# A change to a kernel

A Trainium2 kernel in raw Bass. Each change is traced through the code before it is run; then its result is given, and at the end why.

## The inputs

From the reference program:

~~~python
D_MODEL = 1024
BATCH = 1
SEQ = 512
DEPTH = 2
GRID_W = 64
CTX_LEN = 256
EPS = 1e-6
ATTN_Q_BLOCK = 128
NA_HEADS = 4
NA_HEAD_DIM = 64
NA_WIN_H = 8
NA_WIN_W = 16
NA_WIDTH = NA_HEADS * NA_HEAD_DIM
MLA_HEADS = 4
MLA_Q_RANK = 256
MLA_KV_RANK = 128
MLA_NOPE_DIM = 64
MLA_ROPE_DIM = 32
MLA_V_DIM = 64
MLA_WIDTH = MLA_HEADS * MLA_V_DIM
ROPE_THETA = 10000.0
GLA_HEADS = 4
GLA_DK = 64
GLA_DV = 128
GLA_KW = GLA_HEADS * GLA_DK
GLA_VW = GLA_HEADS * GLA_DV
GLA_GATE_RANK = 16
GLA_TAU = 16.0
GLA_CHUNK = 64
N_BRANCH = 3
N_EXPERTS = 16
EXPERT_FF = 1024
EC_CAPACITY = 2
IN_SIZES = (NA_WIDTH, NA_WIDTH, NA_WIDTH,
            MLA_Q_RANK, MLA_KV_RANK, MLA_ROPE_DIM,
            GLA_KW, GLA_KW, GLA_VW, GLA_GATE_RANK, GLA_GATE_RANK, GLA_VW,
            D_MODEL, D_MODEL, D_MODEL)
D_IN = sum(IN_SIZES)
kernel_name = 'hybrid_na_mla_gla_ec_diffusion_block'
_drawn_inputs = setup_inputs
def setup_inputs(seed: int = 0) -> dict:
    key = jax.random.key(seed)
    ks = iter(jax.random.split(key, 32))
    def nrm(shape, std):
        return jax.random.normal(next(ks), shape, jnp.float32) * std
    def gain(shape):
        return 1.0 + nrm(shape, 0.02)
    D = D_MODEL
    return {
        'x': nrm((BATCH, SEQ, D), 1.0),
        'c': nrm((BATCH, D), 1.0),
        'ctx': nrm((BATCH, CTX_LEN, D), 1.0),
        'c_ctx': nrm((D,), 1.0),
        'ada_w': nrm((DEPTH, D, 6 * D), 0.5 * D ** -0.5),
        'ada_b': nrm((DEPTH, 6 * D), 0.01),
        'norm1': gain((DEPTH, D)),
        'norm2': gain((DEPTH, D)),
        'w_in': nrm((DEPTH, D, D_IN), D ** -0.5),
        'na_rpb': nrm((DEPTH, NA_HEADS, 2 * NA_WIN_H - 1, 2 * NA_WIN_W - 1), 0.1),
        'mla_q_norm': gain((DEPTH, MLA_Q_RANK)),
        'mla_w_uq': nrm((DEPTH, MLA_Q_RANK, MLA_HEADS * (MLA_NOPE_DIM + MLA_ROPE_DIM)), MLA_Q_RANK ** -0.5),
        'mla_kv_norm': gain((DEPTH, MLA_KV_RANK)),
        'mla_w_ukv': nrm((DEPTH, MLA_KV_RANK, MLA_HEADS * (MLA_NOPE_DIM + MLA_V_DIM)), MLA_KV_RANK ** -0.5),
        'gla_w_af': nrm((DEPTH, GLA_GATE_RANK, GLA_KW), GLA_GATE_RANK ** -0.5),
        'gla_b_af': 1.0 + nrm((DEPTH, GLA_KW), 0.5),
        'gla_w_ab': nrm((DEPTH, GLA_GATE_RANK, GLA_KW), GLA_GATE_RANK ** -0.5),
        'gla_b_ab': 1.0 + nrm((DEPTH, GLA_KW), 0.5),
        'gla_o_norm': gain((DEPTH, GLA_DV)),
        'w_br_a': nrm((DEPTH, NA_WIDTH, D), NA_WIDTH ** -0.5),
        'w_br_b': nrm((DEPTH, MLA_WIDTH, D), MLA_WIDTH ** -0.5),
        'w_br_c': nrm((DEPTH, GLA_VW, D), GLA_VW ** -0.5),
        'w_out': nrm((DEPTH, D, D), D ** -0.5),
        'moe_router': nrm((DEPTH, D, N_EXPERTS), D ** -0.5),
        'moe_w_gate': nrm((DEPTH, N_EXPERTS, D, EXPERT_FF), D ** -0.5),
        'moe_w_up': nrm((DEPTH, N_EXPERTS, D, EXPERT_FF), D ** -0.5),
        'moe_w_down': nrm((DEPTH, N_EXPERTS, EXPERT_FF, D), EXPERT_FF ** -0.5),
        'final_norm': gain((D,)),
    }
def setup_inputs(seed=0):
    import zlib
    import numpy as np
    out = dict(_drawn_inputs(seed))
    spreads = {}
    factors = {'ada_b': 4.844,
     'norm1': 7.158,
     'norm2': 6.112,
     'na_rpb': 8.0,
     'mla_q_norm': 8.0,
     'mla_kv_norm': 8.0,
     'gla_o_norm': 8.0,
     'final_norm': 3.116}
    for name, (base, spread) in spreads.items():
        noise = np.random.default_rng([zlib.crc32(name.encode()), seed]).standard_normal(out[name].shape)
        drawn = base * np.exp(spread * noise) if base else spread * noise
        out[name] = __import__('jax').numpy.asarray(drawn.astype(out[name].dtype))
    for name, factor in factors.items():
        out[name] = (out[name] * factor).astype(out[name].dtype)
    return out
~~~

## The kernel

This version passes the check below. Parts that the changes do not touch are left out, as marked.

~~~python
from contextlib import ExitStack
import numpy as np
import concourse.bass as bass
from concourse import mybir
F32 = mybir.dt.float32
F32R = mybir.dt.float32r
ALU = mybir.AluOpType
ACT = mybir.ActivationFunctionType
AX_X = mybir.AxisListType.X
P = 128
D = 1024
KD = D // P
SEQ, CTX = 512, 256
TOK = SEQ + CTX
NT = TOK // P
CT = CTX // P
DEPTH = 2
# ... lines 18 to 28 left out
E = 16
CAPL, CAPC = 2 * SEQ // E, 2 * CTX // E
GE = 4
# ... lines 32 to 36 left out
PAIR_SLOTS = 8
SLOTS_OF = (PAIR_SLOTS + 3, PAIR_SLOTS + 4)
# ... lines 39 to 45 left out
PAIR_LOADS = [(j, matrix, kp) for what, j, kp in PAIR_STEPS for matrix in (("gate", "up") if what == "gu" else ("down",))]
PER_TURN = len(PAIR_LOADS)
PAIR_SEL, PAIR_NEXT_SEL, PAIR_GATHER = 9, 14, len(PAIR_STEPS) - D // P
PAIR_EARLY = 20
def pair_used(what, j):
    return PAIR_SLOTS + PAIR_LOADS.index((j, "up" if what == "gu" else "down", 3)) + 1
# ... lines 52 to 70 left out
K_ID, K_TRI, K_IOTA, K_WIN, K_COS, K_SIN, K_ONE, K_ROW = 0, 128, 384, 448, 512, 640, 768, 896
# ... lines 72 to 77 left out
def constants():
# ... lines 79 to 90 left out
    for tile in range(SEQ // P):
        tok = tile * P + np.arange(P)
        for half, pos in enumerate((tok // GRID_W, tok % GRID_W)):
# ... lines 94 to 101 left out
def hybrid_kernel(nc, a, out):
    ctx = ExitStack()
    with ctx:
# ... lines 105 to 108 left out
        def sems(name):
            return [sem(f"{name}{l}") for l in range(DEPTH)]
# ... lines 111 to 114 left out
        with (nc.sbuf_tensor("oT", [P, KD, TOK], F32) as oT, nc.sbuf_tensor("ring", [P, 2, 16 * KB], F32) as ring,
# ... lines 116 to 131 left out
        modT = [sb(f"modT{l}", [P, 48, 2]) for l in range(DEPTH)]
# ... lines 133 to 135 left out
        st = sb("st", [P, 64])
# ... lines 137 to 146 left out
        oTf = oT[:, :, :].rearrange("p a b -> p (a b)")
# ... lines 148 to 150 left out
        def carve(flat, kb, *dims):
            n = int(np.prod(dims))
            v = flat[:, int(kb * KB):int(kb * KB) + n]
            if len(dims) == 1:
                return v
            names = "abcd"[:len(dims)]
            return v.rearrange(f"p ({' '.join(names)}) -> p {' '.join(names)}",
                               **{c: d for c, d in zip(names, dims)})
        ar = arena[:, :]
# ... lines 160 to 163 left out
        ones = cst[:, K_ONE:K_ONE + P]
        xn1 = carve(ar, 0, NT, D)
        xn2 = carve(oTf, 0, NT, D)
# ... lines 167 to 170 left out
        ada_w = {"na": [carve(ar, 32, KD, 256), carve(ar, 40, KD, 256)], "mla": [carve(ar, 44, KD, 256), carve(ar, 57, KD, 256)]}
        first_w = [carve(oTf, 0, KD, 512)] + [carve(ar, 24 + 16 * i, KD, 512) for i in range(3)]
# ... lines 173 to 184 left out
        softp = [carve(oTf, 0, TOK), carve(ar, 60, TOK)]
        g_log = [carve(oTf, 3, TOK), carve(ar, 63, TOK)]
        b_cum = [carve(oTf, 6, TOK), carve(ar, 66, TOK)]
        e_pos = [carve(oTf, 9, TOK), carve(ar, 69, TOK)]
        e_neg = [carve(oTf, 12, TOK), carve(ar, 72, TOK)]
        k_end = [carve(oTf, 15, TOK), carve(ar, 75, TOK)]
        aT = carve(oTf, 18, TOK)
        scan_keep = carve(ar, 89, TOK)
        decay = sb("decay", [P, 2, 2, NCH])
        naqT, nakT = carve(oTf, 0, 2, TOK), carve(oTf, 6, 2, TOK)
# ... lines 195 to 229 left out
        aff, slot = carve(hTf, 21, NT, E), carve(hTf, 21.5, NT, E)
        p_raw = [carve(ar, 8 * i, 2, D) for i in range(PAIR_SLOTS)]
        p_raw = [p_raw + [carve(oTf, 8 * i, 2, D) for i in range(3)],
                 p_raw + [carve(x_flat, 0, 2, D), carve(oTf, 0, 2, D), carve(ar, 74, 2, D), carve(ar, 82, 2, D)]]
        def raw_pair(l, g, i):
            return p_raw[l][(g * PER_TURN + i) % SLOTS_OF[l]]
        p_hidT, p_xg = carve(ar, 64, KD, CAPL), carve(ar, 66, KD, GE, CAPL)
        c_hidT, c_xg, c_act = carve(ar, 64, KD, ROWS), carve(ar, 67, KD, GE, ROWS), carve(ar, 79, 3, 512)
        fin_row = carve(ar, 90, D)
        fin = carve(ar, 4, SEQ // P, D)
        ps = [ctx.enter_context(nc.psum_tensor(f"ps{i}", [P, 512], F32)) for i in range(8)]
        rpb_scratch = [nc.dram_tensor(f"rpb_scratch{l}", [H * 15, PADW], F32, kind="Internal").ap()
                       for l in range(DEPTH)]
# ... lines 243 to 249 stand in the diff
            return sum(ADA[n] for n in names[:names.index(stage)])
        def ada_late(stage):
            return range(ada_first(stage), ada_first(stage) + ADA[stage])
        def ada_events(stage, point, points):
            h0, n, events = ada_first(stage), ADA[stage] * KD, []
            for i in range(n * point // points, n * (point + 1) // points):
                events.append((h0 + i // KD, i % KD))
                if i >= KD and i % KD == 3:
                    events.append((h0 + i // KD - 1, None))
            if point == points - 1:
                events.append((h0 + ADA[stage] - 1, None))
            return events
        def unit_events(stage, u, place):
            u -= UNITS_AHEAD
            h = ada_first(stage) + u
            if not 0 <= u < ADA[stage]:
                return []
            return {"early": [(h, k) for k in range(KD)], "last": [(h, None)]}.get(place, [])
# ... lines 268 to 281 stand in the diff
            return pair_in[LATE_SLOTS[i - 3]], 16 * (1 + LATE_SLOTS[:i - 3].count(LATE_SLOTS[i - 3]))
        def ada_home(h):
            if h < ada_first("na"):
                return first_w[h // 2][:, :, 256 * (h % 2):256 * (h % 2) + 256]
            return ada_w["na" if h < ada_first("mla") else "mla"][h % 2]
        def chunk_parts(m):
            w = sum(width for _, width in CHUNKS[m])
            return [carve(flat, at + 8 * (m % 2), KD, w) for flat, at in ((ringf, 0), (ring_r, 16), (ring_r, 0))]
        def chunk_count(l, m):
            return 16 * (l * sum(len(c) for c in CHUNKS[m % 2::2]) + sum(len(c) for c in CHUNKS[m % 2:m + 1:2]))
        def segments(l):
            return (LAT, CX) if l < DEPTH - 1 else (LAT,)
        def q_tiles(l):
            return list(range(NT)) if l < DEPTH - 1 else list(range(CT, NT))
# ... lines 296 to 321 left out
        MIX_AT = ([("na", u, place) for u in range(24) for place in (0, 1)] + [("lat", t, place) for t in range(NT) for place in (0, 1)]
                  + [("mla", u, place) for u in range(18) for place in (0, 1)],
                  [("na", u, place) for u in range(16) for place in ((0, 1) if u % 3 == 0 else (0,))]
                  + [("lat", t, place) for t in range(1, NT - 1) for place in (0, 1)]
                  + [("mla", u, place) for u in range(14) for place in ((0, 1) if u % 3 == 0 and u < 12 else (0,))])
        def mix_half(l, stage, u, place):
            return divmod(MIX_AT[l].index((stage, u, place)), 2) if (stage, u, place) in MIX_AT[l] else None
        def mix_ended(l, stage, u):
            for place in (0, 1):
                at = mix_half(l, stage, u, place)
# ... lines 332 to 334 left out
        def mix_bank(l, stage, i):
            if stage == "lat":
# ... lines 337 to 343 left out
        def chunk_end(l, m):
            return sum(job[0] <= m for job in all_jobs(l))
# ... lines 346 to 348 left out
        def split_behind(l, n):
            chunks = [job[0] for job in all_jobs(l)]
            m = chunks[n]
            return m + 1 if m and m + 1 < len(CHUNKS) and n == chunks.index(m) + (chunks.count(m) > 2) else None
        def behind_job(l, name, i):
            if name == "gqk":
                return [("z", u) for u, at in enumerate(((2, 3, 7), (2, 3, 5))[l]) if at == i]
# ... lines 356 to 366 left out
        def first_job(l, name):
            js = projections(l)
            return sum(len(js[g]) for g in ORDER[:ORDER.index(name)])
# ... lines 370 to 377 left out
        x_kept = sem("x_kept")
        p_hi_ok, p_lo_ok = sem("p_hi_ok"), sem("p_lo_ok")
        h_hi_ok, h_raw_ok, h_lo_ok = sem("h_hi_ok"), sem("h_raw_ok"), sem("h_lo_ok")
        ada_up, ada_copied, ada_turned, ada_raw = sem("ada_up"), sem("ada_copied"), sem("ada_turned"), sem("ada_raw")
# ... lines 382 to 416 left out
        pair_in, p_used = [sem(f"pair_in{i}") for i in range(PAIR_SLOTS)] + first_and_pair_in, sem("p_used")
# ... lines 418 to 428 left out
        NJ = [sum(len(v) for v in projections(l).values()) for l in range(DEPTH)]
        NSEG = [len(segments(l)) for l in range(DEPTH)]
        NQ = [len(q_tiles(l)) for l in range(DEPTH)]
        UNITS = [H * n for n in NQ]
        NORMS = [n for l in range(DEPTH) for n in (NT, NQ[l])] + [SEQ // P]
        CTX_NORMS = [n for l in range(DEPTH) for n in (1, NSEG[l] - 1)]
# ... lines 435 to 442 left out
            return [ps[n] for n in ((0, 1, 2) if j < GE - 1 else (4, 5, 3))]
        def up_banks(j):
            return [ps[n] for n in ((3, 6, 7) if j else (0, 1, 2))]
        def gather_banks(g):
            return 2 if g else 3
        def gather_bank(g, dt):
            return ps[6 + dt % 2] if g else ps[dt % 3]
        def slot_bank(g, p):
            return 5 if g else 5 + p
        def slot_row(g, j):
            at = 3 + GE * (g % 2) + j
            return row_at[:, at:at + 1]
        def x_back(ti):
# ... lines 456 to 462 stand in the diff
            return slice(t * P, (t + 1) * P)
        def jobs_done(eng, l, name):
            n = last_job(l, name)
            eng.wait_ge(proj_act, before("proj_act", l) + (n + 1) // 2)
            eng.wait_ge(proj_dve, before("proj_dve", l) + n // 2)
        def units(l):
            return [(h, t) for pair in range(0, H, 2) for t in q_tiles(l) for h in (pair, pair + 1)]
        def order(d):
            c = list(range(CTX // C)), list(range(CTX // C, NCH))
            return c[0] + c[1] if d == 0 else c[0][::-1] + c[1][::-1]
        KV_STEPS = NCH - 1
        def before(name, l):
            if name in ATTENTION:
                return sum(ATTENTION[name](i // 2) for i in range(l))
            return sum(COUNTS[name](i) if callable(COUNTS[name]) else COUNTS[name] for i in range(l))
        ATTENTION = {n: lambda l: UNITS[l] for n in ("s_up", "s_max", "s_exp", "p_up", "p_dve", "sum_ok")}
        ATTENTION |= {"p_act": lambda l: H * (NT - CT), "p_lat": lambda l: H * (NT - CT), "o_up": lambda l: UNITS[l] // 2, "o_ok": lambda l: UNITS[l] // 2}
        TURNS = E // GE
# ... lines 481 to 513 left out
        COUNTS = {
# ... lines 515 to 525 left out
            "sel_ok": TURNS, "selT_up": lambda l: 2 * TURNS * l, "selT_ok": lambda l: 2 * TURNS * l,
            "xg_up": KD * TURNS, "xg_sum_ok": lambda l: (KD if l else KD - len(XG_DVE)) * TURNS, "p_used": PER_TURN * TURNS,
            "lg_up": 2, "gu_silu": 2 * E, "hid_ok": 2 * E, "hidT_up": 2 * E, "hidT_act": 2 * E, "ye_ok": 2 * E, "turn_own": lambda l: (2 + l) * TURNS,
            "sc_up": lambda l: 2 * (TURNS + 1) * NQ[l] * l, "x_ok": lambda l: 2 * (TURNS + 1) * NQ[l] * l,
# ... lines 530 to 539 left out
        def _(sp):
# ... lines 541 to 549 left out
            def ada_load(stage, h):
                if h >= ada_first(stage) + 2:
                    sp.wait_ge(ada_up, h - 1)
                elif stage == "na":
# ... lines 554 to 558 left out
            def late_load(h):
                c0 = 256 * (h % 24)
                sp.dma_start(late_home(h), a["ada_w"][1][:, c0:c0 + 256].rearrange("(k p) n -> p k n", p=P)).then_inc(late_there(h)[0], 16)
            def route_loads():
                for h in ada_late("route")[:3]:
                    late_load(h)
                sp.wait_ge(y_up, 2 * NQ[0])
                for h in ada_late("route")[3:10]:
                    late_load(h)
                sp.wait_ge(y_ok, 2 * NQ[0])
                late_load(ada_late("route")[10])
                for h in ada_late("route")[11:]:
                    sp.wait_ge(ada_up, h - 7)
                    late_load(h)
# ... lines 573 to 578 left out
            def chunks_and_rows(l):
# ... lines 580 to 596 left out
                for stage in ("na", "lat", "mla"):
                    for u in range(NT if stage == "lat" else UNITS[l]):
                        if l == 0 and stage != "lat" and u < ADA[stage]:
                            ada_load(stage, ada_first(stage) + u)
                        i = mix_ended(l, stage, u)
# ... lines 602 to 605 left out
            def pair_loads(l, g):
                for i, (j, matrix, kp) in enumerate(PAIR_LOADS):
                    n = g * PER_TURN + i
                    if n >= SLOTS_OF[l]:
                        sp.wait_ge(p_used, before("p_used", l) + PAIR_SLOTS + (n + 1 - SLOTS_OF[l]))
                    if l == 0 and n == PAIR_SLOTS:
                        sp.wait_ge(xn2_out, 16 * NT)
                        sp.wait_ge(lg_up, 1)
                    if l == 0 and n < PAIR_SLOTS:
                        sp.wait_ge(ada_up, ada_late("route")[3 + max(i for i, slot in enumerate(LATE_SLOTS) if slot == n)] + 1)
                    if l == 0 and n == LOADS_AHEAD:
                        sp.wait_ge(rows_in, 48)
                    if l == 0 and n == SLOTS_OF[l]:
                        for t in range(NT):
                            sp.dma_start(x_acc[t * P:(t + 1) * P, :], x_sb[:, t, :]).then_inc(x_kept, 16)
                    src = a["moe_w_" + matrix][l, bass.ds(g * GE + j, 1), kp * 256:kp * 256 + 256, :]
                    sp.dma_start(raw_pair(l, g, i), src.rearrange("e (k p) n -> p (e k) n", p=P)
                                 ).then_inc(pair_in[n % SLOTS_OF[l]], 16)
            def merge_load(l, j):
# ... lines 625 to 634 left out
                for done in mix_stored:
                    sp.wait_ge(done, before("mix_stored", l) + 8 * sum(job[3] <= j | 1 for job in mix_jobs(l)))
# ... lines 637 to 641 left out
            for l in range(DEPTH):
# ... lines 643 to 647 left out
                    x_loaded(x_in)
                else:
                    sp.dma_start(x_sb[:, CT:NT, :], x_acc[CTX:TOK, :].rearrange("(t p) d -> p t d", p=P)).then_inc(x_in, 16)
                sp.wait_ge(m_ok, before("m_ok", l) + 3 * NSEG[l] * KD)
                out_load(l, 1)
                if l == 0:
                    route_loads()
                sp.wait_ge(y_ok, before("y_ok", l) + 2 * NQ[l])
                for t in range(NT if l == 0 else 0):
                    sp.wait_ge(xn_ok, NORMS[0] + t + 1)
# ... lines 658 to 663 stand in the diff
            sp.wait_ge(stored, 16 * (SEQ // P))
        @block.gpsimd
        def _(pool):
            nc.gpsimd.memset(mst[:, :, :], 1.0)
            nc.gpsimd.memset(router[:, KD, :], 0.0).then_inc(p_used, PAIR_SLOTS)
            def rows_fetched(g):
                if g:
                    pool.wait_ge(xg_up, KD * g)
                for p in range(3):
                    pool.wait_ge(row_at_ok, 4 * g + p + 1)
# ... lines 674 to 688 left out
            for l in range(DEPTH):
# ... lines 690 to 697 left out
                for d, name in enumerate(("gla_w_af", "gla_w_ab")):
# ... lines 699 to 710 left out
                for i, (_, _, seg, j, b) in enumerate(mix_jobs(l)):
                    if 2 * i == sum(at[0] == "na" for at in MIX_AT[l]):
# ... lines 713 to 717 left out
                if l == 0:
# ... lines 719 to 721 left out
                    pool.wait_ge(x_kept, 16 * NT)
                    for g in range(TURNS):
                        rows_added(g, 0)
                        if g + 1 < TURNS:
# ... lines 726 to 728 left out
            pool.wait_ge(y_ok, before("y_ok", DEPTH))
# ... lines 730 to 732 left out
        def _(pe):
            mm, tr = nc.tensor.matmul, nc.tensor.transpose
            def modulation_products(events):
                for h, k in events:
                    alone = h >= ada_first("na")
# ... lines 738 to 743 left out
                    if k == 0:
                        pe.wait_ge(ada_zero, ada_zeroed(h))
                        if h >= 2:
                            pe.wait_ge(ada_raw, h if alone else h - 1)
                    if alone and k == 0:
                        pe.wait_ge(ada_in[h % 2], 16 * ((h - ada_first("na")) // 2 + 1))
# ... lines 750 to 766 left out
            def late_turned(h):
                pe.wait_ge(ada_copied, h + 1)
                pe.wait_ge(ada_raw, h)
# ... lines 770 to 772 left out
            def late_products(hs):
                for i, h in enumerate(hs):
                    late_product(h)
                    if i:
                        late_turned(h - 1)
                late_turned(hs[-1])
# ... lines 779 to 789 left out
            def project_step(l, name, i, k, bank):
# ... lines 791 to 799 left out
                for at, (stationary, moving) in enumerate(parts):
# ... lines 801 to 809 left out
            def mix_steps(l, stage, u, place):
                at = mix_half(l, stage, u, place)
# ... lines 812 to 816 left out
                to, cols = mix_bank(l, stage, i)[:, 0:seg.stop - seg.start], slice(c0, c0 + P)
                for k in range(KD // 2 * half, KD // 2 * (half + 1)):
                    if k == 0:
                        split_there(l, NJ[l] + i)
                        first = i == 0 or MIX_AT[l][2 * i][0] != MIX_AT[l][2 * i - 1][0]
                        if i > (0 if l == 0 or first else 1):
                            pe.wait_ge(mix_copied, before("mix_copied", l) + (i if l == 0 or first else i - 1))
                    for n, (w, h) in enumerate(((w_hi, h_hi), (w_hi, h_lo), (w_lo, h_hi))):
# ... lines 825 to 827 left out
            def norm_and_first_jobs(l):
                s, done = 2 * l, 2 * KD * l
                def turned(k):
                    if k >= 2:
                        pe.wait_ge(h_hi_ok, done + 2 * (k - 2) + 2)
                        pe.wait_ge(h_raw_ok, done + 2 * (k - 2) + 2)
                    for t in range(CT, NT):
                        last = tr(ps[2 + k % 2][:, tile(t - CT)], xn1[:, t, tile(k)], ident)
                    last.then_inc(hl_up, 1)
                    for t in range(CT):
# ... lines 838 to 844 stand in the diff
                split_there(l, 0)
                if l:
                    kept_running(ps[0], 2)
                for k in range(KD):
                    pe.wait_ge(h_lo_ok, KD * l + k + 1)
                    for n, (name, i) in enumerate((("ga", 0), ("ga", 1), ("gqk", 0), ("gqk", 1))):
                        project_step(l, name, i, k, ps[(0, 1, 6, 7)[n]])
                    if k + 2 < KD:
                        turned(k + 2)
            def kept_running(bank, n):
                for _ in range(n):
                    mm(bank[:, :], ident, cst[:, 0:512], start=True, stop=True)
            def norm_transposes(l):
                s = 2 * l + 1
                if l == 0:
                    pe.wait_ge(mod_late, 1)
                    late_products(ada_late("route")[:3])
                else:
                    kept_running(ps[6], 5)
                pe.wait_ge(xn_ok, sum(NORMS[:s + 1]))
# ... lines 865 to 890 left out
            def modulation(l):
# ... lines 892 to 896 left out
                if l == 0:
                    pe.wait_ge(silu_ok, 1)
                    modulation_products(ada_events("first", 0, 1))
                    pe.wait_ge(ada_raw, ADA["first"])
# ... lines 901 to 914 left out
            def decay_logits(l, u):
# ... lines 916 to 919 left out
                for i, seg in enumerate((LAT, CX)):
# ... lines 921 to 1000 left out
            def attention(l, i):
# ... lines 1002 to 1004 left out
                lats = [sum(1 for h, t in us[:u + 1] if t >= CT) for u in range(n)]
                def paired_scores(u):
# ... lines 1007 to 1011 left out
                    if t >= CT:
                        for e, (q, kk) in enumerate(operands):
                            mm(ps[2 * e][:, :], q, kk[:, LAT], start=True, stop=True)
                    for e, (q, kk) in enumerate(operands):
# ... lines 1016 to 1044 left out
                def values(p):
# ... lines 1046 to 1056 left out
                    for e in range(2):
                        last = mm(ps[5][64 * e:64 * e + 64, 384:512], ones[:, 0:64], sum_diag[:, e, :], start=True, stop=True)
                    last.then_inc(o_up, 1)
                stage = ("na", "mla")[i]
                for u in range(n + 2):
                    if u < n:
                        scores(u)
                    if l == 0:
                        modulation_products(unit_events(stage, u, "early"))
                    mix_steps(l, stage, u, 0)
                    if u >= 3 and u % 2:
                        values(u // 2 - 1)
                    if l == 0:
                        modulation_products(unit_events(stage, u, "last"))
                    if 1 <= u <= n:
                        turn_latent(u - 1)
                    mix_steps(l, stage, u, 1)
# ... lines 1074 to 1118 left out
            def merge(l):
                q = 0
                for j in range(KD):
                    for si, seg in enumerate(segments(l)):
                        size = seg.stop - seg.start
                        for b, kts in enumerate(BRANCH_TILES):
# ... lines 1125 to 1128 left out
                            for k in kts:
# ... lines 1130 to 1132 left out
                                for i, (w, x) in enumerate(((hi, oT_hi), (hi, oT_lo), (lo, oT_hi))):
# ... lines 1134 to 1139 left out
                for half in range(2):
                    hi, lo = out_hi_at[half], out_low(half)
                    for t in q_tiles(l):
                        if q >= 4:
                            pe.wait_ge(y_ok, before("y_ok", l) + q - 3)
                        for n, k in enumerate(range(KD) if half else OUT_K):
# ... lines 1146 to 1149 left out
                            for i, (y, w) in enumerate(((y_hi, hi), (yT_lo, hi), (y_hi, lo))):
# ... lines 1151 to 1161 left out
            def gate_row_product(l, n):
# ... lines 1163 to 1165 left out
                mm(ps[n % 2][:, :], ones, diag.rearrange("p a b -> p (a b)"), start=True, stop=True).then_inc(grow_up, 1)
            def route(l):
                if l == 0:
                    late_product(ada_late("route")[3])
# ... lines 1170 to 1174 left out
                if l == 0:
                    late_product(ada_late("route")[4])
                    late_turned(ada_late("route")[3])
                pe.wait_ge(aff_ok, before("aff_ok", l) + 1)
                for t in q_tiles(l):
                    bank, r, at = (ps[1], 0, t - CT) if t >= CT else (ps[2], 0, t)
                    last = tr(bank[r:r + E, tile(at)], aff[:, t, :], ident)
                last.then_inc(affT_up, 1)
                if l == 0:
                    for h in ada_late("route")[5:]:
                        late_product(h)
# ... lines 1186 to 1192 stand in the diff
                for t in q_tiles(l):
                    r, at = (0, t - CT) if t >= CT else (32, t)
                    last = tr(ps[3 if t >= CT else 4][:, t * E:(t + 1) * E], slotT[r:r + E, tile(at)], ident[r:r + E, r:r + E])
                last.then_inc(slot_up, 1)
            def pair_arrived(l, g, i):
                n = g * PER_TURN + i
                slot = n % SLOTS_OF[l]
                pe.wait_ge(pair_in[slot], 16 * (slot_landings(l, slot) + n // SLOTS_OF[l] + 1))
            def experts_in_groups(l):
                GATHER_AT = ((0, 1), (2, 3), (4, 5), (6, 7))
                def gate_up(g, j, first, final):
                    for kp in range(4):
# ... lines 1205 to 1208 left out
                        for kk in range(2):
                            k = 2 * kp + kk
                            for r, w in enumerate((gate[:, kk, 0:512], up[:, kk, 0:512], gate[:, kk, 512:1024])):
# ... lines 1212 to 1217 left out
                        last.then_inc(p_used, 2)
# ... lines 1219 to 1223 left out
                def down(g, j, gathers=False):
# ... lines 1225 to 1230 left out
                    for kp in range(4):
# ... lines 1232 to 1246 left out
                        last.then_inc(p_used, 1)
                def hidden_turned(g, j):
# ... lines 1249 to 1251 left out
                    for b, rows in enumerate((c_act[0:ROWS, 0, :], g_hid[0:ROWS, :])):
# ... lines 1253 to 1272 left out
                def turn(g, first, final):
                    pe.wait_ge(*scaled_by(g, KD - 2))
                    pe.wait_ge(*scaled_by(g, KD - 1))
                    gate_up(g, 0, first, final)
                    for j in range(1, GE):
                        gate_up(g, j, first, final)
# ... lines 1279 to 1282 left out
                        hidden_turned(g, j)
                    down(g, GE - 1, gathers=not final)
                slots_found(0)
                kept_running(ps[3], 6)
                for dt in range(KD):
                    gather(0, dt)
                pe.wait_ge(weights_ok, 1)
                pe.wait_ge(row_at_ok, 4)
                turn(0, True, False)
                for g in range(1, TURNS - 1):
# ... lines 1293 to 1299 stand in the diff
                def gate_up(g, n):
                    _, j, kp = PAIR_STEPS[n]
                    i = PAIR_LOADS.index((j, "gate", kp))
                    if kp == 0 and j >= 2:
                        pe.wait_ge(hid_ok, before("hid_ok", l) + g * 8 + (2 * (j - 2) + 2))
                    pair_arrived(l, g, i)
                    pair_arrived(l, g, i + 1)
                    for kk in range(2):
                        k = 2 * kp + kk
                        if kk and pair_turned_after(n) is not None:
# ... lines 1310 to 1316 left out
                    last.then_inc(p_used, 2)
                def down(g, n):
# ... lines 1319 to 1332 left out
                    last.then_inc(p_used, 1)
# ... lines 1334 to 1351 left out
                def selection_turned(g, first):
                    pe.wait_ge(sel_ok, before("sel_ok", l) + g + 1)
                    if not first:
# ... lines 1355 to 1369 left out
                def last_scatter(p, q):
                    m = p * nq + q
                    if q == 0:
                        pe.wait_ge(ye_ok, before("ye_ok", l) + (TURNS - 1) * 8 + 4 * p + 4)
                        pe.wait_ge(selT_ok, before("selT_ok", l) + (TURNS - 1) * 2 + 2)
                    if m >= 2:
                        pe.wait_ge(x_ok, before("x_ok", l) + (TURNS - 1) * nq + (m - 1))
                    t, cols = q_tiles(l)[q // 2], slice(512 * (q % 2), 512 * (q % 2) + 512)
                    mm(ps[6 + q % 2][:, :], selT_l[:, p, tile(t - CT)], ye_l[:, p, cols], start=True, stop=True).then_inc(sc_up, 1)
                def turn(g, first, final):
                    if not first:
                        pe.wait_ge(xg_sum_ok, before("xg_sum_ok", l) + g * KD + KD)
                    for n, (what, j, kp) in enumerate(PAIR_STEPS):
                        if first and n < 4:
# ... lines 1384 to 1389 left out
                        if not first and n < nq:
                            scatter(g - 1, n)
                        if n == PAIR_SEL:
                            selection_turned(g, first)
# ... lines 1394 to 1400 left out
                for g in range(1, TURNS - 1):
                    turn(g, False, False)
                turn(TURNS - 1, False, True)
                for q in range(nq):
                    last_scatter(1, q)
            for l in range(DEPTH):
# ... lines 1407 to 1419 left out
                route(l)
                if l < DEPTH - 1:
# ... lines 1422 to 1425 left out
        def _(act):
# ... lines 1427 to 1450 left out
            def mix_split(l, stage, u):
                i = mix_ended(l, stage, u)
                if i is not None and split_behind(l, NJ[l] + i) is not None:
                    chunk_high(l, split_behind(l, NJ[l] + i))
            def square(s, ti, junk):
                t = NT - NORMS[s] + ti
                do(junk[:, t - (CT if s == 2 * DEPTH else 0), :], x_sb[:, t, :], ACT.Square, accum_out=st[:, t:t + 1]).then_inc(nrm_ss, 1)
            def rooted(s, ti):
                t = NT - NORMS[s] + ti
                act.wait_ge(nrm_ms, sum(NORMS[:s]) + ti + 1)
                do(st[:, 16 + t:17 + t], st[:, 8 + t:9 + t], ACT.Sqrt).then_inc(nrm_root, 1)
            def scattered_rows_squared(l, junk):
                s = 2 * l + 2
                for ti in range(NORMS[s]):
                    if l < DEPTH - 1:
# ... lines 1466 to 1478 left out
            def modulated_high(l):
                for k in range(KD):
                    for i, (up, seg, bank) in enumerate(((hl_up, LAT, ps[2 + k % 2]), (hc_up, CX, ps[4 + k % 2]))):
                        act.wait_ge(up, KD * 2 * l + k + 1 if i == 0 else KD * sum(CTX_NORMS[:2 * l]) + k + 1)
# ... lines 1483 to 1486 left out
            def late_copied(h):
                act.wait_ge(ada_up, h + 1)
                act.wait_ge(ada_turned, h)
                do(ada_row[0:ADA_ROWS, :], late_sums(h)[0][0:ADA_ROWS, :], ACT.Copy).then_inc(ada_copied, 1)
            def late_kept(h):
                act.wait_ge(ada_turned, h + 1)
                m = 2 * (h % 24)
                do(modT[1][:, m:m + 2, :], late_sums(h)[1].rearrange("p (c s) -> p c s", s=2), ACT.Copy).then_inc(ada_raw, 1)
            def late_rows(hs):
                for h in hs:
                    late_copied(h)
                    late_kept(h - 1)
            def latents_squared(l, u):
# ... lines 1500 to 1510 left out
                if u == NT:
                    act.wait_ge(mla_ms, before("mla_ms", l) + 1)
                    do(mst[:, 2, :], mst[:, 1, :], ACT.Sqrt).then_inc(mla_root, 1)
            def attention(l, i):
# ... lines 1515 to 1517 left out
                def exps(u):
# ... lines 1519 to 1525 left out
                    if t >= CT:
                        src = s_bias[:, u % 2, :] if i == 0 else ps[2 * (u % 2)][:, :]
                        do(prob[:, u % 2, LAT], src, ACT.Exp, bias=st[:, c + 2:c + 3], accum_out=st[:, c + 3:c + 4])
                    do(prob[:, u % 2, CX], ps[2 * (u % 2) + 1][:, 0:CTX], ACT.Exp, bias=st[:, c + 2:c + 3],
                       accum_out=st[:, c + 4:c + 5]).then_inc(s_exp, 1)
                def copy(u):
                    if us[u][1] < CT:
                        return
                    act.wait_ge(p_lat, before("p_lat", idx) + sum(t >= CT for _, t in us[:u + 1]))
# ... lines 1535 to 1537 left out
                for u in range(n + 1):
# ... lines 1539 to 1542 left out
                    mix_split(l, ("na", "mla")[i], u)
                    if i == 0:
                        latents_squared(l, u)
            def grouped(l):
                def silu(g, j):
                    act.wait_ge(p_used, before("p_used", l) + g * PER_TURN + pair_used("gu", j))
# ... lines 1549 to 1554 left out
                def hidden_copied(g, j):
                    if j:
                        act.wait_ge(p_used, before("p_used", l) + g * PER_TURN + pair_used("down", j - 1))
# ... lines 1558 to 1595 left out
                for g in range(1, TURNS - 1):
                    turn(g, False)
                turn(TURNS - 1, True)
            def paired(l):
                def silu(g, j):
                    act.wait_ge(p_used, before("p_used", l) + g * PER_TURN + pair_used("gu", j))
# ... lines 1602 to 1605 left out
                def hidden_copied(g, j):
                    if j:
                        act.wait_ge(p_used, before("p_used", l) + g * PER_TURN + pair_used("down", j - 1))
# ... lines 1609 to 1619 left out
                def turn(g, final):
                    for n, (what, j, kp) in enumerate(PAIR_STEPS):
# ... lines 1622 to 1632 left out
                for g in range(1, TURNS - 1):
                    turn(g, False)
                turn(TURNS - 1, True)
            for l in range(DEPTH):
                if l == 0:
# ... lines 1638 to 1640 left out
                    act.wait_ge(p_used, PAIR_SLOTS)
# ... lines 1642 to 1649 left out
                for n, (name, i) in enumerate((("ga", 0), ("ga", 1), ("gqk", 0), ("gqk", 1))):
                    copied(l, name, i, ps[(0, 1, 6, 7)[n]])
                def softplus(u):
# ... lines 1653 to 1655 left out
                    for i, seg in enumerate((LAT, CX)):
# ... lines 1657 to 1660 left out
                    link(do(sp, sp, ACT.Exp, scale=-1.0))
                    do(sp, sp, ACT.Ln, bias=1.0).then_inc(sp_ok, 1)
                def decays(u):
# ... lines 1664 to 1666 left out
                    do(e_pos[u % 2], b_cum[u % 2], ACT.Exp, scale=1.0 / 16).then_inc(g_exp, 1)
                    do(e_neg[u % 2], b_cum[u % 2], ACT.Exp, scale=-1.0 / 16).then_inc(g_exp, 1)
# ... lines 1669 to 1694 left out
                for ti, t in enumerate(q_tiles(l)):
# ... lines 1696 to 1702 left out
                def roots(ti):
                    act.wait_ge(go_ms, before("go_ms", l) + ti + 1)
                    do(stm[:, 2, 0:H], stm[:, 1, 0:H], ACT.Sqrt).then_inc(go_root, 1)
# ... lines 1706 to 1792 left out
                for ti in range(NQ[l]):
                    act.wait_ge(y_ok, before("y_ok", l) + NQ[l] + ti + 1)
                    square(s2, ti, xn2)
                    if ti:
                        rooted(s2, ti - 1)
                    if ti < 2 * NSEG[l]:
                        gate_copied(2 * NSEG[l] + ti)
                rooted(s2, NQ[l] - 1)
                if l == 0:
                    late_copied(ada_late("route")[0])
# ... lines 1803 to 1808 stand in the diff
                act.wait_ge(aff_sh, before("aff_sh", l) + 1)
                do(aff[:, q0:NT, :], aff[:, q0:NT, :], ACT.Exp).then_inc(aff_exp, 1)
                if l == 0:
# ... lines 1812 to 1817 stand in the diff
            v = nc.vector
            own = [0]
            def link(ins):
                own[0] += 1
                ins.then_inc(dve_own, 1)
                dve.wait_ge(dve_own, own[0])
            def chunk_low(l, m):
                raw, hi, lo = chunk_parts(m)
                dve.wait_ge(p_hi_ok, before("p_hi_ok", l) + m + 1)
                v.tensor_tensor(lo, raw, hi.bitcast(F32), ALU.subtract).then_inc(p_lo_ok, 1)
# ... lines 1828 to 1839 left out
            def mix_taken(l, stage, u):
                i = mix_ended(l, stage, u)
# ... lines 1842 to 1848 left out
                v.tensor_copy(mix_out[i % 2][:, 0:size], mix_bank(l, stage, i)[:, 0:size]).then_inc(mix_copied, 1)
                if split_behind(l, NJ[l] + i) is not None:
                    chunk_low(l, split_behind(l, NJ[l] + i))
            def mean(s, ti):
                t = NT - NORMS[s] + ti
                dve.wait_ge(nrm_ss, sum(NORMS[:s]) + ti + 1)
                v.tensor_scalar(st[:, 8 + t:9 + t], st[:, t:t + 1], 1.0 / D, EPS, ALU.mult, ALU.add).then_inc(nrm_ms, 1)
            def scaled(s, ti):
                t = NT - NORMS[s] + ti
                dve.wait_ge(nrm_root, sum(NORMS[:s]) + ti + 1)
                link(v.reciprocal(st[:, 24 + t:25 + t], st[:, 16 + t:17 + t]))
                if s == 2 * DEPTH:
                    v.scalar_tensor_tensor(fin[:, ti, :], x_sb[:, t, :], st[:, 24 + t:25 + t], fin_row, ALU.mult, ALU.mult).then_inc(fin_ok, 1)
                else:
                    v.tensor_scalar((xn2 if s % 2 else xn1)[:, t, :], x_sb[:, t, :], st[:, 24 + t:25 + t], None, ALU.mult).then_inc(xn_ok, 1)
# ... lines 1864 to 1872 left out
            def modulation_rows(events):
                for h, k in events:
# ... lines 1875 to 1879 left out
                    if k is None:
# ... lines 1881 to 1883 left out
                        v.tensor_reduce(modT[h // 24][:, m:m + 2, :], groups, AX_X, ALU.add).then_inc(ada_raw, 1)
# ... lines 1885 to 1896 left out
            def modulate(l):
                s = 2 * l + 1
                if CTX_NORMS[s]:
                    for k in range(KD):
                        dve.wait_ge(hc_up, KD * sum(CTX_NORMS[:s]) + k + 1)
# ... lines 1902 to 1905 left out
            def modulated_low(l):
                for k in range(KD):
                    for i, (seg, bank) in enumerate(((LAT, ps[2 + k % 2]), (CX, ps[4 + k % 2]))):
# ... lines 1909 to 1938 left out
            def attention(l, i):
# ... lines 1940 to 1942 left out
                def maxima(u):
# ... lines 1944 to 1949 left out
                    if t < CT:
                        v.tensor_reduce(st[:, c + 2:c + 3], cx[:, 0:CTX], AX_X, ALU.max, negate=True).then_inc(s_max, 1)
                        return
                    if i == 0:
                        r = 6 - 2 * (t - CT)
                        v.tensor_tensor_reduce(s_bias[:, u % 2, :], lat[:, :], bias[:, h, r:r + 8, :].rearrange("p a b -> p (a b)"),
                                               1.0, NEG, ALU.add, ALU.max, st[:, c:c + 1])
                    else:
                        v.reduce_max(st[:, c:c + 1], lat[:, :], AX_X)
                    link(v.reduce_max(st[:, c + 1:c + 2], cx[:, 0:CTX], AX_X))
                    v.tensor_reduce(st[:, c + 2:c + 3], st[:, c:c + 2], AX_X, ALU.max, negate=True).then_inc(s_max, 1)
# ... lines 1961 to 1965 left out
                def inverted(u):
                    c = 32 + 8 * (u % 4)
                    dve.wait_ge(s_exp, before("s_exp", idx) + u + 1)
                    if us[u][1] >= CT:
                        link(v.tensor_tensor(st[:, c + 5:c + 6], st[:, c + 3:c + 4], st[:, c + 4:c + 5], ALU.add))
                        link(v.reciprocal(st[:, c + 6:c + 7], st[:, c + 5:c + 6]))
                    else:
                        link(v.reciprocal(st[:, c + 6:c + 7], st[:, c + 4:c + 5]))
                    v.tensor_scalar(sum_diag[:, u % 2, :], ident, st[:, c + 6:c + 7], None, ALU.mult).then_inc(sum_ok, 1)
# ... lines 1975 to 1980 left out
                for u in range(n + 2):
                    if u < n:
                        maxima(u)
                    if l == 0:
                        modulation_rows(unit_events(("na", "mla")[i], u, "early"))
                    if u >= 3 and u % 2:
                        normalise(u // 2 - 1)
                    if l == 0:
                        modulation_rows(unit_events(("na", "mla")[i], u, "last"))
                    mix_taken(l, ("na", "mla")[i], u)
# ... lines 1991 to 2000 left out
            def grouped(l):
# ... lines 2002 to 2010 left out
                def results(g, j):
                    dve.wait_ge(p_used, before("p_used", l) + g * PER_TURN + pair_used("down", j))
# ... lines 2013 to 2026 left out
                def one_hot(g, first):
                    if not first:
                        dve.wait_ge(slots_up, 3 * g)
                    v.tensor_copy(turn_s[:, 0, :, :], slot[:, :, bass.ds(g * GE, GE)]).then_inc(turn_own, 1)
                    if first:
# ... lines 2032 to 2057 left out
                def turn(g, first, final):
# ... lines 2059 to 2075 left out
                for g in range(1, TURNS - 1):
                    turn(g, False, False)
                turn(TURNS - 1, False, True)
# ... lines 2079 to 2081 left out
            def paired(l):
# ... lines 2083 to 2090 left out
                def results(g, j):
                    dve.wait_ge(p_used, before("p_used", l) + g * PER_TURN + pair_used("down", j))
# ... lines 2093 to 2097 left out
                def one_hot(g, first):
                    if not first:
                        dve.wait_ge(selT_up, before("selT_up", l) + g * 2)
                    v.tensor_copy(turn_s[:, 0, q0:NT, :], slot[:, q0:NT, bass.ds(g * GE, GE)]).then_inc(turn_own, 1)
# ... lines 2102 to 2117 left out
                def last_added(p, q):
                    t, cols = q_tiles(l)[q // 2], slice(512 * (q % 2), 512 * (q % 2) + 512)
                    dve.wait_ge(sc_up, before("sc_up", l) + (TURNS - 1 + p) * nq + (q + 1))
                    v.tensor_tensor(x_sb[:, t, cols], x_sb[:, t, cols], ps[6 + q % 2][:, :], ALU.add).then_inc(x_ok, 1)
                def turn(g, first, final):
                    for n, (what, j, kp) in enumerate(PAIR_STEPS):
# ... lines 2124 to 2127 left out
                        if not first and n < nq:
# ... lines 2129 to 2138 left out
                for g in range(1, TURNS - 1):
                    turn(g, False, False)
                turn(TURNS - 1, False, True)
                dve.wait_ge(small_in, before("small_in", DEPTH) + 16)
# ... lines 2143 to 2149 left out
            for l in range(DEPTH):
# ... lines 2151 to 2154 left out
                if l == 0:
# ... lines 2156 to 2158 left out
                    events = ada_events("first", 0, 1)
                    late = events.index((ADA["first"] - 2, 0))
                    modulation_rows(events[:late])
                    chunk_low(l, 0)
                    modulation_rows(events[late:])
                dve.wait_ge(ada_raw, (ADA["first"], 32)[l])
# ... lines 2165 to 2170 left out
                for n, (name, i) in enumerate((("ga", 0), ("ga", 1), ("gqk", 0), ("gqk", 1))):
# ... lines 2172 to 2177 left out
                def sums(u):
                    d, kt, g = u // 2, u % 2, g_log[u % 2]
                    for i, seg in enumerate((LAT, CX)):
# ... lines 2181 to 2310 left out
                dve.wait_ge(ada_raw, (ada_first("route"), 48)[l])
# ... lines 2312 to 2399 left out
                link(v.tensor_reduce(st[:, 48 + q0:48 + NT], lg, AX_X, ALU.max))
                v.tensor_tensor(aff[:, q0:NT, :], lg, st[:, 48 + q0:48 + NT].unsqueeze(2).to_broadcast([P, nt, E]), ALU.subtract
                                ).then_inc(aff_sh, 1)
                dve.wait_ge(aff_exp, before("aff_exp", l) + 1)
                link(v.tensor_reduce(st[:, 48 + q0:48 + NT], aff[:, q0:NT, :], AX_X, ALU.add))
                link(v.reciprocal(st[:, 56 + q0:56 + NT], st[:, 48 + q0:48 + NT]))
                v.tensor_tensor(aff[:, q0:NT, :], aff[:, q0:NT, :], st[:, 56 + q0:56 + NT].unsqueeze(2).to_broadcast([P, nt, E]),
# ... lines 2407 to 2419 left out
                link(v.tensor_tensor_scan(slotT[r, :], ones[r, 0:1].to_broadcast([both, SEQ]), chosen[r, :], 0.0, ALU.mult, ALU.add))
# ... lines 2421 to 2423 left out
                if NSEG[l] > 1:
                    v.tensor_copy(slot[:, 0:CT, :], ps[4][:, 0:CT * E].rearrange("p (t e) -> p t e", e=E))
                v.tensor_copy(slot[:, CT:NT, :], ps[3][:, CT * E:NT * E].rearrange("p (t e) -> p t e", e=E)).then_inc(slot_ok, 1)
                dve.wait_ge(slot_ok, before("slot_ok", l) + 1)
                (grouped if l < DEPTH - 1 else paired)(l)
# ... lines 2429 to 2444 left out
~~~

## The check

Each version is built for the chip and then run in the instruction-level simulator with its race detector on. The run must end, and the outputs must be finite and agree with the reference within bounds. A version can fail by a data race, a semaphore race, a deadlock, NaN or inf, wrong values, a read of memory that it has not written, or a refusal by the build. The simulator fills memory that was never written with NaN and refuses most reads of bytes that still belong to an earlier tile.

## Change 1, to the kernel above

~~~diff
--- before.py
+++ after.py
@@ -243,7 +243,7 @@
         mix_spill = [nc.dram_tensor(f"mix_spill{l}", [KD, P, 3, TOK], F32, kind="Internal").ap() for l in range(DEPTH)]
         xn2_spill = nc.dram_tensor("xn2_spill", [TOK, D], F32, kind="Internal").ap()
         x_acc = nc.dram_tensor("x_acc", [TOK, D], F32, kind="Internal").ap()
-        ADA = {"first": 8, "na": 20, "mla": 7, "route": 13}
+        ADA = {"first": 8, "na": 20, "mla": 1, "route": 13, "edge": 6}
         UNITS_AHEAD, LOADS_AHEAD = 2, 5
         def ada_first(stage):
             names = list(ADA)
@@ -268,14 +268,21 @@
         def ada_bank(h):
             return ps[7] if h >= ada_first("na") else ps[2 + h % 2]
         def ada_zeroed(h):
-            return 1 + sum(h >= ada_first(stage) for stage in list(ADA)[1:])
+            return 1 + sum(h >= ada_first(stage) for stage in ("na", "mla", "route"))
         def late_sums(h):
             return ps[6 + h % 2][:, 0:256], ps[0][:, 0:4]
         LATE_SLOTS = (0, 1, 2, 4, 5, 6, 7, 3, 0, 1)
         def late_home(h):
+            if h >= ada_first("edge"):
+                slot = edge_slot(h)
+                return carve(ar, 8 * slot, KD, 256) if slot < PAIR_SLOTS else carve(oTf, 8 * (slot - PAIR_SLOTS), KD, 256)
             i = h - ada_first("route")
             return carve(hTf, 8 * i, KD, 256) if i < 3 else carve(ar, 8 * LATE_SLOTS[i - 3], KD, 256)
+        def edge_slot(h):
+            return (TURNS * PER_TURN + h - ada_first("edge")) % SLOTS_OF[0]
         def late_there(h):
+            if h >= ada_first("edge"):
+                return pair_in[edge_slot(h)], 16 * (slot_landings(DEPTH - 1, edge_slot(h)) - (1 if edge_slot(h) < NT else 0))
             i = h - ada_first("route")
             if i < 3:
                 return w_in[i], 48 * slot_count(0, KD - 1, W_SLOTS) + 16
@@ -456,7 +463,8 @@
             return pair_in[ti], 16 * slot_landings(DEPTH - 1, ti)
         def slot_landings(l, slot):
             loads = sum(len(range(slot, TURNS * PER_TURN, slots)) for slots in SLOTS_OF[:l] if slot < slots)
-            return loads + max(1, LATE_SLOTS.count(slot)) + (1 if l and slot < NT else 0)
+            late = l * [edge_slot(h) for h in ada_late("edge")].count(slot)
+            return loads + max(1, LATE_SLOTS.count(slot)) + late + (1 if l and slot < NT else 0)
         def slot_count(l, j, slots):
             return sum(1 for k in range(KD) if k % slots == j % slots) * l + j // slots + 1
         def tile(t):
@@ -658,6 +666,9 @@
                     sp.dma_start(xn2_spill[t * P:(t + 1) * P, :], xn2[:, t, :]).then_inc(xn2_out, 16)
                 for g in range(0, TURNS):
                     pair_loads(l, g)
+                for i, h in enumerate(ada_late("edge") if l == 0 else ()):
+                    sp.wait_ge(p_used, before("p_used", l) + PAIR_SLOTS + TURNS * PER_TURN + i + 1 - SLOTS_OF[l])
+                    late_load(h)
             for ti in range(SEQ // P):
                 sp.wait_ge(fin_ok, ti + 1)
                 sp.dma_start(out[0][ti * P:(ti + 1) * P, :], fin[:, ti, :]).then_inc(stored, 16)
@@ -838,7 +849,7 @@
                         last = tr(ps[4 + k % 2][:, tile(t)], xn1[:, t, tile(k)], ident)
                     last.then_inc(hc_up, 1)
                 if l:
-                    kept_running(ps[0], 17)
+                    kept_running(ps[0], 9)
                 pe.wait_ge(xn_ok, sum(NORMS[:s + 1]))
                 turned(0)
                 turned(1)
@@ -1186,7 +1197,7 @@
                         late_turned(h - 1)
                     late_turned(ada_late("route")[-1])
                     kept_running(ps[5], 3)
-                    pe.wait_ge(ada_raw, 48)
+                    pe.wait_ge(ada_raw, ada_first("edge"))
                 else:
                     kept_running(ps[6], 15)
                 pe.wait_ge(top_ok, before("top_ok", l) + 1)
@@ -1293,7 +1304,7 @@
                     turn(g, False, False)
                 turn(TURNS - 1, False, True)
                 pe.wait_ge(ye_ok, before("ye_ok", l + 1) - 2)
-                kept_running(ps[0], 7)
+                late_products(ada_late("edge"))
             def experts_paired(l):
                 nq = 2 * NQ[l]
                 gelu_banks = [[ps[0], ps[1]], [ps[2], ps[3]]]
@@ -1803,6 +1814,7 @@
                     late_rows(ada_late("route")[1:3])
                     late_kept(ada_late("route")[2])
                 modulate(l)
+                do(st[:, 62:63], ones[:, 0:1], ACT.Exp)
                 if l == 0:
                     late_copied(ada_late("route")[3])
                     late_rows(ada_late("route")[4:5])
@@ -1812,6 +1824,11 @@
                     late_rows(ada_late("route")[5:])
                     late_kept(ada_late("route")[-1])
                 (grouped if l < DEPTH - 1 else paired)(l)
+                if l < DEPTH - 1:
+                    late_copied(ada_late("edge")[0])
+                    late_rows(ada_late("edge")[1:])
+                    late_kept(ada_late("edge")[-1])
+                    do(st[:, 63:64], ones[:, 0:1], ACT.Sqrt)
                 scattered_rows_squared(l, xn1 if l < DEPTH - 1 else fin)
         @block.vector
         def _(dve):
~~~

### Trace

1. Hunks in order.
- `ADA` becomes first 8, na 20, mla 1, route 13, edge 6.
- `ada_zeroed` names its stages explicitly.
- `late_home`, `edge_slot` and `late_there` give six late halves homes in the pair ring, on semaphores `pair_in[...]`.
- `slot_landings` adds `late`.
- SP issues six edge loads behind `pair_loads` of layer 0.
- `kept_running(ps[0], 17)` becomes 9.
- The PE wait in `route` becomes `ada_raw >= ada_first("edge")`.
- At the end of the grouped experts, `kept_running(ps[0], 7)` becomes `late_products(ada_late("edge"))`, which uses ps[0], ps[6] and ps[7].
- ACT gains an `Exp` into `st[:, 62:63]`, the edge copies, and a `Sqrt` into `st[:, 63:64]`.

2. Stage numbers. The starts are na 8, mla 28, route 29, edge 42, and the total is 48, as `48` in `dve.wait_ge(ada_raw, (ada_first("route"), 48)[l])` needs. Layer 0 uses halves 0 to 23, all below 29. At layer 1 norm1, DVE waits for `ada_raw` 32. Halves 24 to 31 are the first 1024 columns of shift and of scale, and route now yields 29 to 41, so 32 is reached in layer 0. Edge holds 42 and 43 (end of the second scale) and 44 to 47 (second gate), and both are needed only after the wait for 48.

3. Route parity and slot reuse. Route started at 35 and now starts at 29, both odd, so `ps[6 + h % 2]` alternates as before. Load 40 waits for `ada_up` 33, which is half 32 done. That is route index 3 in slot 0, the slot that index 11 reuses. Load 41 waits for 34, which frees slot 1.

4. Stage mla with one half. `unit_events("mla", 2, ...)` yields h = 28 only, with home `ada_w["mla"][0]`. SP loads it at u = 0. Lines 554 to 558, which guard the home, are left out, but the first mla half was already 28.

5. Edge slots. PER_TURN is 48 (four experts with eight gate and up loads and four down loads each), and TURNS * PER_TURN is 192. 192 % 11 = 5, so halves 42 to 47 take slots 5, 6, 7, 8, 9, 10. Homes are `ar` 40, 48 and 56 KB and `oTf` 0, 8 and 16 KB, the same places as `p_raw[0]`. Each holds 8 * 256 = 2048 floats, like [2, 1024]. Edge load 0 waits for `p_used` 8 + 192 + 1 - 11 = 190, which is load 181 used, the last one in slot 5. Load 5 waits for 195, which is load 186 in slot 10. Every reuse has its release.

6. Landing counts. Slot 5: 17 pair loads (5 to 181), one route landing, one edge landing and one x_back, 20 in all. The edge wait subtracts the last, 16 * 19. Slot 8: 17 + 1 + 1 = 19, and nothing is subtracted. Layer 1 pair loads start from `slot_landings(1, slot)`, which includes `late`. In layer 0 the factor `l` makes `late` 0. The sums agree.

7. Can something else meet the wait for 16 * 19 on `pair_in[5]`? `x_back(5)` increments the same semaphore. The read-back of x can start once the scattered rows are in, and nothing printed ties that to the landing of half 42. The Trainium skill's DMA page warns that two DMAs in flight on one semaphore can fill each other's count. The edge load is issued about ten pair loads before the end of the turn, so in time it lands early. The issuer of the read-back is left out, so this stays a possible semaphore race, not a shown one.

8. Banks at the start of the edge products. PE first waits for `ye_ok` short of its total by 2, so only the last expert's output is unread, in banks `(4, 5, 3)`. ps[6] and ps[7] last held the final gate and up products, which had to be read before `hidden_turned` and `down`. ps[0] held down of j = 2, covered by the `ye_ok` wait. The start is clean.

9. The handshake inside `late_products`. It runs product 42, product 43, turned 42, and on to product 47, turned 46, turned 47. `late_turned(h)` waits for `ada_copied` h + 1 and `ada_raw` h. For h = 43, `ada_raw` 43 means that ACT has read half 42 out of `ps[0][:, 0:4]`, so the next product into ps[0] is safe. ACT runs `late_copied(42)`, then for each later h a copy and `late_kept(h - 1)`, and finally `late_kept(47)`. The waits pair up without a cycle, and the last `ada_raw` is 48.

10. What does PE do after `late_turned(47)`? That wait was `ada_raw` 47 only. The product writes `ps[0][:, 0:4]` and signals `ada_turned` 48. ACT then waits `ada_turned, h + 1` = 48 and reads `late_sums(h)[1]`, which is ps[0], into `modT[1]`. On PE, the expert function ends there. Layer 1 enters `norm_and_first_jobs`, whose printed body has `if l:` and `kept_running(ps[0], 9)` ahead of `pe.wait_ge(xn_ok, ...)`. `kept_running` is `mm(bank[:, :], ident, cst[:, 0:512], start=True, stop=True)`, a write to all 512 columns of ps[0]. No printed wait for `ada_raw` 48 lies between.

11. Is there such a wait elsewhere on PE? In `route` the same pattern ended with `late_turned(ada_late("route")[-1])`, then `kept_running(ps[5], 3)` on another bank, then a wait for the full `ada_raw`. The edge tail has neither. The `ada_raw` wait printed in `modulation` is inside `if l == 0`. Lines 892 to 896 and 1407 to 1419 are left out and are not guessed at. The removed `kept_running(ps[0], 7)` had no ACT reader, so the layer 1 filler needed no wait for ACT before this change. The new reader makes it a PE write against an ACT read of the same bytes, released by the same signal. The PSUM page of the Trainium skill calls any two engines on one bank and quadrant at once a collision, and the read may also get filler values.

12. The ACT additions. Column 62 is written by DVE in attention (c + 6 with c = 56), but before `y_ok`, which ACT has waited for. Layer 1 attention comes long after the layer 0 write. Column 63 has no printed user, and `st` has 64 columns. `ones` is SBUF constant data, legal for ACTIVATE. The two writes only move table loads.

13. Weighing. Counts, slots and homes hold. The fault met on nearly any schedule is the overwrite of ps[0] by the layer 1 filler while ACT still has to read half 47. The shared count on `pair_in[5]` comes second, since its deciding lines are unseen. The forecast is a data race on PSUM bank 0. A pass would need a PE wait in the omitted lines.

Verdict before the run: it fails with a data race (chance of passing: 21 in 100).

### Result

The version failed with a data race.

~~~text
PsumBankConflict: PSUM bank conflict (core 0): Activation READ(ps0) and the earlier PE WRITE(ps0) both use PSUM bank 0, partitions 0-31, and nothing orders them: the earlier instruction is PE instruction #7826 and engine Activation is only synchronized with PE instructions through #7816.
Prior Instruction I-10536 :  PE Matmult out=[dt.float32@ps0_set:[[512, 128], [1, 512]]] in=[dt.float32@cst_set:[[902, 128], [1, 512]], dt.float32@cst_set:[[902, 128], [1, 128]]] start_tensor_calc=True stop_tensor_calc=True tile_size=(128, 128) tile_position=(0, 0) 
Current Instruction I-16932 : ACT Activation wait:S[ada_turned]>=48 out=[dt.float32@modT1_set+92:[[96, 128], [1, 4]]] in=[dt.float32@ps0_set:[[512, 128], [1, 4]], 0, 1, 0] func=ActivationFunctionType.Copy  update:S[ada_raw]++1
  F
~~~

## Trying a fix

Step 10 found it: the PE Matmult over `ps0` is the filler; ACT's `ada_turned` >= 48 read into `modT1` is half 47. PE needs `ada_raw` 48 first. Step 7's `pair_in[5]` count is also mended: waiting before the last `down` orders any read-back behind the landing.

~~~diff
--- before.py
+++ after.py
@@ -1293,4 +1293,6 @@
                             pe.wait_ge(row_at_ok, 4 * g + 8)
                         hidden_turned(g, j)
+                    if final:
+                        pe.wait_ge(*late_there(ada_first("edge")))
                     down(g, GE - 1, gathers=not final)
                 slots_found(0)
@@ -1306,4 +1308,5 @@
                 pe.wait_ge(ye_ok, before("ye_ok", l + 1) - 2)
                 late_products(ada_late("edge"))
+                pe.wait_ge(ada_raw, 48)
             def experts_paired(l):
                 nq = 2 * NQ[l]
~~~

ACT raises `ada_raw` to 48 without needing PE again, so the filler follows the read. The earlier wait should not deadlock: load 42 needs `p_used` 190, and the last `down` starts after 8 + 144 + 44 = 196. Read-back of x likely needs that expert's rows, so its increment follows the landing. The remaining risk is a layer 1 load, in lines not shown, into `ar` or `oTf` homes while the edge products still read them. Chance of passing: 74 in 100.

The patched version passed the check.

The run confirms the patch within this check; it was not run on a chip. The wait for `ada_raw` 48 cures the fault and gives up the overlap of the layer 1 fillers with ACT's last read. The wait before the last `down` holds that product until half 42 has landed. "orders any read-back behind the landing" guesses at the left-out issuer, and no run tested that hunk alone or showed that fault.

## Why change 1 failed

The rule that decides the case comes from the message and from the Trainium skill's PSUM page: two engines may not use one bank and quadrant with nothing that orders them. Before the change no late half was read from bank 0 at this point, so a filler there needed no wait for `ada_raw`. Now `late_turned(hs[-1])` waits one count short of the last read.

A chip could be harmed too. Besides a collision, the filler can replace the sums that become the tail of layer 1's second gate.

The trace in hindsight. Steps 10 and 11 decided it. The failing run settles that the left-out lines 892 to 896 and 1407 to 1419 hold no saving wait.

Step 11 is false in "released by the same signal". `ada_turned` 48 releases only ACT's read; PE's filler is not released by it and follows the product into `ps[0]` in program order.

Recounted and right: starts 28, 29, 42; slots 5 to 10; waits 190 and 195; 20 and 19 landings.

Step 7 rested on left-out lines, and neither run settles it. The patched version keeps the shared count on `pair_in[5]` and puts a PE wait for half 42 before the last `down`. If the read-back follows the last expert's rows, its increment is ordered after the new wait, and so also after the landings that the edge product's own later wait for half 42 counts. Neither wait can then race with it. That order is likely but not printed. Step 12's ordering by "long after" was a guess for column 62; the message does not touch it.

To carry over. When a PE tail now ends in a product that another engine reads from PSUM, find PE's next write to that bank, warm-up fillers of the next layer included, and require a wait that covers the last read, not only the one before it.
